# A change to a kernel

A Trainium2 kernel in Tile. Each change is traced through the code before it is run; then its result is given, and at the end why.

## The inputs

From the reference program:

~~~python
D_MODEL = 1024
BATCH = 1
SEQ = 512
DEPTH = 1
HEAD_DIM = 64
A_Q_HEADS = 8
A_KV_HEADS = 2
A_WINDOW = 128
B_GROUPS = ((128, 1), (512, 4), (2048, 16))
B_HEADS_PER_GROUP = 8
A_WIDTH = A_Q_HEADS * HEAD_DIM
B_WIDTH = B_HEADS_PER_GROUP * HEAD_DIM
N_BRANCHES = 2
N_BUCKETS = 32
MAX_DISTANCE = 1024
REL_HEADS = A_Q_HEADS + len(B_GROUPS) * B_HEADS_PER_GROUP
PROJ_SIZES = (A_WIDTH, A_KV_HEADS * HEAD_DIM, A_KV_HEADS * HEAD_DIM,
              len(B_GROUPS) * B_WIDTH, len(B_GROUPS) * B_WIDTH, len(B_GROUPS) * B_WIDTH,
              A_WIDTH, B_WIDTH, N_BRANCHES * D_MODEL)
IN_WIDTH = sum(PROJ_SIZES)
EPS = 1e-6
NEG_INF = -1e30
DEPTH_2 = 2
D_MIX = D_MODEL
A_HEADS = 4
A_WIDTH_2 = A_HEADS * HEAD_DIM
A_CHUNK = 128
B_HEADS = 8
B_DK = 64
B_DV = 64
B_WIDTH_2 = B_HEADS * B_DV
B_CONV = 4
B_CHUNK = 64
C_HEADS = 4
C_DK = 32
C_DV = 64
C_KEY = C_HEADS * C_DK
C_WIDTH = C_HEADS * C_DV
C_RANK = 16
C_TAU = 16.0
C_CHUNK = 64
D_FF = 2816
EPS_2 = 1e-5
def setup_inputs(seed=0):
    out = dict(first_inputs(seed))
    for name, value in second_inputs(seed + 1).items():
        if name != "x":
            out[name + "_2"] = value
    return out
def setup_inputs(seed=0):
    import zlib
    import numpy as np
    out = dict(_drawn_inputs(seed))
    spreads = {}
    factors = {'norm_gain': 8.0,
     'q_norm_a': 8.0,
     'k_norm_a': 8.0,
     'q_norm_b': 8.0,
     'k_norm_b': 8.0,
     'sink_a': 8.0,
     'b_merge': 8.0,
     'sgu_ln_g_2': 8.0,
     'sgu_ln_b_2': 58.326,
     'sgu_b_2': 3.52,
     'gdn_norm_g_2': 2.719,
     'gla_gate_up_2': 3.661,
     'gla_gate_b_2': 8.0,
     'gla_norm_g_2': 5.053}
    for name, (base, spread) in spreads.items():
        noise = np.random.default_rng([zlib.crc32(name.encode()), seed]).standard_normal(out[name].shape)
        drawn = base * np.exp(spread * noise) if base else spread * noise
        out[name] = jnp.asarray(drawn.astype(out[name].dtype))
    for name, factor in factors.items():
        out[name] = (out[name] * factor).astype(out[name].dtype)
    return out
~~~

## The kernel

This version passes the check below. Parts that the changes do not touch are left out, as marked.

~~~python
import math
from contextlib import ExitStack
import numpy as np
import concourse.bass as bass
import concourse.tile as tile
from concourse import mybir
from concourse.masks import make_identity
from concourse._compat import with_exitstack
F32 = mybir.dt.float32
F32R = mybir.dt.float32r
BF16 = mybir.dt.bfloat16
AF = mybir.ActivationFunctionType
ALU = mybir.AluOpType
AX = mybir.AxisListType
PSUM = bass.MemoryType.PSUM
DRAM = bass.MemoryType.DRAM
T = 512
D = 1024
NT = 4
NEG = -1e30
ALPHA = (2.0 * 2) ** 0.25
BIAS_SPECS = (
# ... lines 23 to 27 left out
def _t5_bucket(rel):
    half, max_exact = 16, 8
    ret = (rel > 0).astype(np.int64) * half
    n = np.abs(rel)
    nf = np.maximum(n, max_exact).astype(np.float32)
    large = max_exact + (np.log(nf / np.float32(max_exact)) / np.float32(math.log(1024 / max_exact))
                         * np.float32(half - max_exact)).astype(np.int32)
    large = np.minimum(large, half - 1)
    return ret + np.where(n < max_exact, n, large)
def _onehot():
    oh = np.zeros((64, 4, 512), np.float32)
    for g, (w, off, stride, lim, mult) in enumerate(BIAS_SPECS):
        for i in range(w + 127):
            rel = (w - 1 - i) + off
            if abs(rel) <= lim and rel % mult == 0:
                oh[int(_t5_bucket(np.array(rel * stride))), g, i] = 1.0
            else:
                oh[32, g, i] = 1.0
    return oh
def _pairsel():
    e = np.zeros((128, 4, 128), np.float32)
    for p in range(4):
        for j in range(2):
            e[2 * p + j, p, j * 64:(j + 1) * 64] = 1.0
    return e
# ... lines 53 to 55 left out
    same = (m // 64) == (i // 64)
# ... lines 57 to 69 left out
def _blockdiag():
    return (np.arange(128)[:, None] // 32 == np.arange(256)[None, :] // 64).astype(np.float32)
def _gather():
    g = np.zeros((128, 15, 128), np.float32)
    for m in range(15):
        for j in range(128):
            g[16 * (j // 16) + m, m, j] = 1.0
    return g
CONSTS = {"c_onehot": _onehot(), "c_pairsel": _pairsel(), "c_masks": _masks(), "c_blockdiag": _blockdiag(),
          "c_gather": _gather()}
def build(ctx, tc, A, out, stage="all"):
    nc = tc.nc
    V, S, G, PE = nc.vector, nc.scalar, nc.gpsimd, nc.tensor
    const = ctx.enter_context(tc.tile_pool(name="const", bufs=1))
    xpool = ctx.enter_context(tc.tile_pool(name="xT", bufs=1))
    ident = const.tile([128, 128], F32, name="ident")
    make_identity(nc, ident)
    mhalf = const.tile([128, 64], F32, name="mhalf")
    G.memset(mhalf, -0.5)
    xTh = xpool.tile([128, 8, T], F32R, name="xTh")
    xTl = xpool.tile([128, 8, T], F32R, name="xTl")
    uid = [0]
    def weights(es, nst, nw, side="left"):
        return pool(es, nm("w"), side), nst, nw
    def nm(s):
        uid[0] += 1
        return f"{s}{uid[0]}"
    def pool(es, name, side="left"):
        return es.enter_context(tc.tile_pool(name=name, bufs=1, side=side, reuse_waits="tile"))
    def mm(o, a, b, start=True, stop=True):
        PE.matmul(o, a, b, start=start, stop=stop)
    B = {}
    def banks(es, **n):
        B.clear()
        for name, bufs in n.items():
            B[name] = es.enter_context(tc.tile_pool(name=nm("ps" + name), bufs=bufs, space=PSUM, reuse_waits="tile"))
    def bank(name):
        return B[name].tile([128, 512], F32, tag="bank", name=nm(name))
    def mmbank():
        return bank("mm")
    def mxbank():
        return bank("mx")
    def bcast(t, n, total_shape=None):
        return t.unsqueeze(len(t.shape)).to_broadcast(list(t.shape) + [n])
    def rows(src):
        n = src.shape[-1]
        return bass.AP(tensor=src.tensor, offset=src.offset, ap=[[0, 128], [1, n]])
    def powhalf(o, i, mul, add):
        n = o.shape[-1]
        G.tensor_scalar(out=o, in0=i, scalar1=mul, scalar2=add, op0=ALU.mult, op1=ALU.add)
        G.tensor_tensor(out=o, in0=o, in1=mhalf[:, 0:n], op=ALU.pow)
    def split(hi, lo, src, eng=None):
        S.activation(hi, src, AF.Copy)
        V.tensor_sub(lo, src, hi.bitcast(F32))
    class Piece:
        def __init__(self, src, k0, nk, c0, ncol, w=None):
            wp, nst, nw = w or WP
            self.hk = nk // 2
            self.parts = []
            for h in range(2):
                r = (k0 + h * self.hk) * 128
                st = wp.tile([128, self.hk, ncol], F32, tag="wst", name=nm("wst"), bufs=nst)
                nc.sync.dma_start(st, src[r:r + self.hk * 128, c0:c0 + ncol].rearrange("(k p) c -> p k c", p=128))
                hi = wp.tile([128, self.hk, ncol], F32R, tag="wh", name=nm("wh"), bufs=nw)
                lo = wp.tile([128, self.hk, ncol], F32R, tag="wl", name=nm("wl"), bufs=nw)
                split(hi, lo, st)
                self.parts.append((hi, lo))
        def at(self, k):
            hi, lo = self.parts[k // self.hk]
            return hi[:, k % self.hk, :], lo[:, k % self.hk, :]
    WP = weights(ctx, 2, 4)
    later = []
    def flush():
        todo = later[:]
        later.clear()
        for f in todo:
            f()
    def mm3(o, ah, al, bh, bl, start, stop):
        mm(o, al, bh, start, False)
        mm(o, ah, bl, False, False)
        mm(o, ah, bh, False, stop)
    def ws_block(src, c0, nm_, sink, nk=8, xh=None, xl=None):
        xh = xTh if xh is None else xh
        xl = xTl if xl is None else xl
        for m in range(0, nm_, 2):
            g = min(2, nm_ - m)
            pc = Piece(src, 0, nk, c0 + m * 128, g * 128)
            ps = [mmbank() for _ in range(g)]
            for kh in range(0, nk, pc.hk):
                for j in range(g):
                    for k in range(kh, kh + pc.hk):
                        wh, wl = pc.at(k)
                        mm3(ps[j], wh[:, j * 128:(j + 1) * 128], wl[:, j * 128:(j + 1) * 128],
                            xh[:, k, :], xl[:, k, :], k == 0, k == nk - 1)
            flush()
            for j in range(g):
                sink(m + j, ps[j])
    def as_pieces(src, c0, ncol, nk=8):
        per = 4 if ncol > 256 else 8
        return [Piece(src, k1, min(per, nk - k1), c0, ncol) for k1 in range(0, nk, per)]
    def as_block(src, c0, ncol, sink, tok, nk=8, xh=None, xl=None, pcs=None):
        xh = xTh if xh is None else xh
        xl = xTl if xl is None else xl
        per = 4 if ncol > 256 else 8
        pcs = pcs or as_pieces(src, c0, ncol, nk)
# ... lines 175 to 185 left out
    def nat(t):
        return slice(t * 128, (t + 1) * 128)
    def perm(t):
        return slice(t, T, 4)
    def to_T(src, t):
        for h in range(2):
            half_T(src, t, h)
    def half_T(src, t, h):
        ps = mxbank()
        for j in range(4):
            PE.transpose(ps[:, j * 128:(j + 1) * 128], src[:, (4 * h + j) * 128:(4 * h + j + 1) * 128], ident)
        pv = ps.rearrange("p (k c) -> p k c", k=4)
        split(xTh[:, 4 * h:4 * h + 4, nat(t)], xTl[:, 4 * h:4 * h + 4, nat(t)], pv)
    def open_xr(side):
        A["xres"] = ExitStack()
        A["xr"] = pool(A["xres"], nm("xr"), side).tile([128, NT, D], F32, name=nm("xr"))
    def block1(ahead):
# ... lines 203 to 206 left out
        banks(esw, mm=3, mx=4, oa=1)
        dp = ctx.enter_context(tc.tile_pool(name="b1d", bufs=1, space=DRAM))
        with tc.tile_pool(name="b1n", bufs=4, side="right", reuse_waits="tile") as np_:
            gb = np_.tile([128, D], F32, tag="gb", name="gb", bufs=1)
            nc.scalar.dma_start(gb, rows(A["norm_gain"][0]))
            for t in range(NT):
                xt = np_.tile([128, D], F32, tag="xt", name=nm("xt"))
                nc.sync.dma_start(xt, A["x"][0, nat(t), :])
                hn = np_.tile([128, D], F32, tag="hn", name=nm("hn"))
                ss = np_.tile([128, 1], F32, tag="ss", name=nm("ss"))
                S.activation(hn, xt, AF.Square, accum_out=ss)
                rs = np_.tile([128, 1], F32, tag="rs", name=nm("rs"))
# ... lines 219 to 223 left out
        first = as_pieces(w_in, 0, 512)
        gq = {}
        for br in "ab":
            g = op.tile([128, 2], F32, name=f"gqk{br}")
# ... lines 228 to 230 left out
            o = op.tile([128, 1], F32, name=f"gq{br}")
# ... lines 232 to 234 left out
        sinkb = op.tile([128, 8], F32, name="sinkb")
        nc.sync.dma_start(sinkb, rows(A["sink_a"][0]))
        scr = dp.tile([4, 8, 512], F32, name="scr")
        with tc.tile_pool(name="b1b", bufs=1, side="right", reuse_waits="tile") as bp:
            oh = bp.tile([64, 4, 512], F32, name="oh")
            nc.scalar.dma_start(oh, A["c_onehot"])
            rb = bp.tile([64, 32], F32, name="rb")
            V.memset(rb[32:64], NEG)
            nc.scalar.dma_start(rb[0:32], A["rel_bias"])
            for g in range(4):
                ps = mxbank()
                mm(ps[0:8, :], rb[:, 8 * g:8 * g + 8], oh[:, g, :])
                vt = bp.tile([8, 512], F32, tag="vt", name=nm("vt"), bufs=2)
                S.activation(vt, ps[0:8, :], AF.Copy)
                nc.scalar.dma_start(scr[g], vt)
        psel = op.tile([128, 4, 128], F32R, name="psel")
        with tc.tile_pool(name="b1e", bufs=1, side="right", reuse_waits="tile") as ep:
            e32 = ep.tile([128, 4, 128], F32, name="e32")
            nc.scalar.dma_start(e32, A["c_pairsel"])
            S.activation(psel, e32, AF.Copy)
        oT = [op.tile([128, 4, T], F32, name=f"oT{g}") for g in range(4)]
        mst = [op.tile([128, 4, 8], F32, name=f"mst{g}") for g in range(4)]
        dst = [op.tile([128, 4, 8], F32, name=f"dst{g}") for g in range(4)]
        es1 = ExitStack()
        ap = pool(es1, "b1a")
        kbd = ap.tile([128, 4, 2, T], F32, name="kbd")
# ... lines 261 to 263 left out
        qT = ap.tile([128, 4, T], F32, name="qT")
        def headnorm(ps, nh, outs=None):
            w = nh * 64
            qn = ap.tile([128, 512], F32, tag="qn", name=nm("qn"), bufs=4)
            S.activation(qn[:, 0:w], ps, AF.Copy)
            sq = ap.tile([128, 512], F32, tag="sq", name=nm("sq"), bufs=1)
            S.activation(sq[:, 0:w], qn[:, 0:w], AF.Square)
            ss = ap.tile([128, 8], F32, tag="ss", name=nm("ss"), bufs=3)
            V.tensor_reduce(out=ss[:, 0:nh], in_=sq[:, 0:w].rearrange("p (h d) -> p h d", h=nh), axis=AX.X, op=ALU.add)
            rs = ap.tile([128, 8], F32, tag="rs", name=nm("rs"), bufs=3)
# ... lines 274 to 278 left out
        def group(g):
# ... lines 280 to 286 left out
            bias = ap.tile([128, 8, W], F32, tag="bias", name=nm("bias"), bufs=1)
            nc.scalar.dma_start(bias, bass.AP(tensor=scr.tensor, offset=scr.offset + g * 8 * 512,
                                              ap=[[1, 128], [512, 8], [1, W]]))
            def put_q(t, ps):
                qn = headnorm(ps, 8)
                def post():
                    tp = mxbank()
                    for p in range(4):
                        PE.transpose(tp[:, p * 128:(p + 1) * 128], qn[:, p * 128:(p + 1) * 128], ident)
                    S.activation(qT[:, :, nat(t)], tp.rearrange("a (p c) -> a p c", p=4), AF.Copy, scale=gq[br])
                later.append(post)
            v = {}
            def put_k(t, ps):
                qn = headnorm(ps, 8)
                def post():
                    tp = mxbank()
                    for p in range(4):
                        PE.transpose(tp[:, p * 128:(p + 1) * 128], qn[:, p * 128:(p + 1) * 128], ident)
                    tv = tp.rearrange("a (p c) -> a p c", p=4)
                    S.activation(kbd[0:64, :, 0, nat(t)], tv[0:64], AF.Copy)
                    V.tensor_copy(kbd[64:128, :, 1, nat(t)], tv[64:128])
                later.append(post)
            def put_v(t, ps):
                v[t] = ap.tile([128, 512], F32, tag="v", name=nm("v"), bufs=7)
                S.activation(v[t][:, 0:ps.shape[-1]], ps, AF.Copy)
            def put_kva(t, ps):
                kd = ap.tile([128, 2, 2, 64], F32, tag="kd", name=nm("kd"), bufs=2)
                headnorm(ps[:, 0:128], 2, [kd[:, :, j, :] for j in range(2)])
                def post():
                    tp = mxbank()
                    for k in range(2):
                        PE.transpose(tp[:, k * 128:(k + 1) * 128], kd[:, k].rearrange("p j d -> p (j d)"), ident)
                    tv = tp[:, 0:256].rearrange("a (p c) -> a p c", p=2)
                    S.activation(kbd[0:64, 0:2, 0, nat(t)], tv[0:64], AF.Copy)
                    V.tensor_copy(kbd[64:128, 0:2, 1, nat(t)], tv[64:128])
                later.append(post)
                put_v(t, ps[:, 128:256])
# ... lines 324 to 330 left out
            if g == 1:
                vsh = []
                for s in range(5):
                    vs = ap.tile([128, 512], F32, tag="v", name=nm("vsh"), bufs=7)
# ... lines 335 to 344 left out
            def span(t):
                if g >= 2:
                    return 0, 128, t * 128
                k0 = t * 128 + off
                return max(0, -k0), min(W, T - k0), k0
            nmx, es, ets, oacc = {}, {}, {}, {}
            def scores(t, p):
                lo, hi, k0 = span(t)
                w = hi - lo
                if p == 0:
                    nmx[t] = ap.tile([128, 8], F32, tag="nmx", name=nm("nmx"), bufs=3)
                e = es[t, p] = ap.tile([128, 2, W], F32, tag="e", name=nm("e"), bufs=4)
# ... lines 357 to 384 left out
            def chunks(t):
                lo, hi, _ = span(t)
                return (lo // 128, -(-hi // 128)) if g == 0 else (0, nchunk)
            def turn(t, p):
# ... lines 389 to 391 left out
                eTs = ets[t, p] = ap.tile([128, 2, 3, 128], F32, tag="eT", name=nm("eT"), bufs=3)
# ... lines 393 to 429 left out
        m1, d1 = (op.tile([128, 4, 8], F32, name=n) for n in ("m1", "d1"))
        for g in range(4):
            group(g)
            if g == 1:
                md = dp.tile([2, T, 8], F32, name="md")
# ... lines 435 to 438 left out
        for br, c0 in (("a", 5376), ("b", 5888)):
            gates[br] = op.tile([128, 4, T], F32, name=f"gate{br}")
            def put_gate(p, ps, br=br):
                S.activation(gates[br][:, p, :], ps, AF.Copy)
# ... lines 443 to 449 left out
        def headrows(src, g):
            ps = mxbank()
            for t in range(NT):
                PE.transpose(ps[0:8, nat(t)], src[:, t, :], ident)
            ch = cp.tile([128, T], F32R, name=f"ch{g}")
            cl = cp.tile([128, T], F32R, name=f"cl{g}")
            G.memset(ch.bitcast(F32), 0.0)
            G.memset(cl.bitcast(F32), 0.0)
            split(ch[0:8], cl[0:8], ps[0:8, :])
            chl[g] = (ch, cl)
        ea = cp.tile([128, 4, 8], F32, name="ea")
        V.tensor_tensor(out=ea, in0=sinkb.unsqueeze(1).to_broadcast([128, 4, 8]), in1=mst[0], op=ALU.subtract)
# ... lines 462 to 466 left out
        mx = cp.tile([128, 4, 8], F32, name="mxall")
        V.tensor_max(mx, mg_[1], mg_[2])
        V.tensor_max(mx, mx, mg_[3])
        den = cp.tile([128, 4, 8], F32, name="den")
# ... lines 471 to 480 left out
        bm = yp.tile([128, 16], F32, name="bm")
# ... lines 482 to 484 left out
        for br in "ab":
            yh[br] = yp.tile([128, 4, T], F32R, name=f"yh{br}")
            yl[br] = yp.tile([128, 4, T], F32R, name=f"yl{br}")
            gt = gates[br].rearrange("p k c -> p (k c)")
            S.activation(gt, gt, AF.Silu)
        def gate(br, groups):
            for p in range(4):
                y = cp.tile([128, T], F32, tag="y", name=nm("y"), bufs=3)
                for i, g in enumerate(groups):
# ... lines 494 to 498 left out
                    else:
                        o = y if i == 0 else cp.tile([128, T], F32, tag="y2", name=nm("y2"), bufs=3)
# ... lines 501 to 513 left out
        mh = mp.tile([128, 8, T], F32R, name="mh")
        ml = mp.tile([128, 8, T], F32R, name="ml")
        sgm = {}
        def merge_gates(mg):
            for b in range(2):
                def sink(m, ps, b=b):
                    i = b * 8 + mg + m
                    s = sgm[i] = yp.tile([128, T], F32, tag="sgm", name=nm("sgm"), bufs=8)
                    S.activation(s, ps, AF.Sigmoid, bias=bm[:, i:i + 1])
                ws_block(w_in, 6400 + b * 1024 + mg * 128, 2, sink)
        def merge(mg):
            def sink_a(m, ps):
                V.tensor_mul(sgm[mg + m], sgm[mg + m], ps)
            def sink_b(m, ps):
                a, b = sgm[mg + m], sgm[8 + mg + m]
                V.tensor_mul(b, b, ps)
                G.tensor_tensor(out=a, in0=a, in1=b, op=ALU.add)
                split(mh[:, mg + m, :], ml[:, mg + m, :], a)
            ws_block(A["w_branch_a"][0], mg * 128, 2, sink_a, nk=4, xh=yh["a"], xl=yl["a"])
            ws_block(A["w_branch_b"][0], mg * 128, 2, sink_b, nk=4, xh=yh["b"], xl=yl["b"])
# ... lines 534 to 544 left out
            def sink(t, ps, h=h):
                xs = xr[:, t, h * 512:(h + 1) * 512]
                V.tensor_add(xs, xs, ps)
                def post():
                    half_T(xr[:, t, :], t, h)
                    S.activation(xs, xs, AF.Copy, scale=2 * ALPHA)
                later.append(post)
# ... lines 552 to 556 left out
    def lnorm(t, po, scale, g, b, pl, done):
        xs = A["xr"][:, t, :]
        st = pl.tile([128, 4], F32, tag="lnst", name=nm("lnst"), bufs=2)
        s0, s1, nmu, rs = (st[:, i:i + 1] for i in range(4))
        hs = [slice(h * 512, (h + 1) * 512) for h in range(2)]
        for h in range(2):
            V.tensor_tensor_reduce(out=xs[:, hs[h]], in0=po(h), in1=xs[:, hs[h]], scale=scale, scalar=0.0 if h == 0 else s0,
                                   op0=ALU.add, op1=ALU.add, accum_out=s0 if h == 0 else s1)
        V.tensor_scalar(out=nmu, in0=s1, scalar1=-1.0 / D, scalar2=None, op0=ALU.mult)
        xn = pl.tile([128, D], F32, tag="lnx", name=nm("lnx"), bufs=1)
        sq = pl.tile([128, D], BF16, tag="lnq", name=nm("lnq"), bufs=1)
        S.activation(sq, xs, AF.Square, bias=nmu, accum_out=rs)
        powhalf(rs, rs, 1.0 / D, 1e-5)
        V.scalar_tensor_tensor(out=xn, in0=xs, scalar=nmu, in1=g, op0=ALU.add, op1=ALU.mult)
        for h in range(2):
            V.scalar_tensor_tensor(out=xs[:, hs[h]], in0=xn[:, hs[h]], scalar=rs, in1=b[:, hs[h]], op0=ALU.mult, op1=ALU.add)
            if done:
                done(t, h)
    def put_out(t, h):
        hc = slice(h * 512, (h + 1) * 512)
        nc.sync.dma_start(out[0, nat(t), hc], A["xr"][:, t, hc])
    def ln_rows(pl, names, l):
        o = []
        for n in names:
            r = pl.tile([128, D], F32, name=nm("lnr"))
            nc.scalar.dma_start(r, rows(A[n][l]))
            o.append(r)
        return o
    def next_tile(t, scale):
        to_T(A["xr"][:, t, :], t)
        S.activation(A["xr"][:, t, :], A["xr"][:, t, :], AF.Copy, scale=scale)
    def open_ffn(l, f, pre=None):
        es, w = pre[0:2] if pre else (ExitStack(), None)
        w = w or weights(es, 3, 5, "right")
        return es, w, [Piece(A[f"{f}_{n}_2"][l], 0, 8, 0, 256, wp) for n, wp in (("w1", w), ("w3", WP if pre else w))], []
    def hidden_tiles(pl, bufs):
        return tuple(pl.tile([128, 2, T], F32R, tag=n, name=nm(n), bufs=bufs) for n in ("hh", "hl"))
    def prod(o, pc, j, n0, n1):
        for k in range(8):
            wh, wl = pc.at(k)
            mm3(o, wh[:, j * 128:(j + 1) * 128], wl[:, j * 128:(j + 1) * 128], xTh[:, k, n0:n1],
                xTl[:, k, n0:n1], k == 0, k == 7)
    def act(sa, pa, pb, oh, ol):
        S.activation(sa, pa, AF.Silu)
        V.tensor_mul(sa, sa, pb)
        split(oh, ol, sa)
    def hidden_half(pl, pre, n0, bufs):
        if not pre[3]:
            pre[3].extend(hidden_tiles(pl, bufs))
        hh, hl = pre[3]
        ab = [mmbank().rearrange("p (j n) -> p j n", j=2) for _ in range(2)]
        for i in range(2):
            for j in range(2):
                prod(ab[i][:, j, :], pre[2][i], j, n0, n0 + 256)
        sa = pl.tile([128, T], F32, tag="sa", name=nm("sa"), bufs=min(bufs, 2)).rearrange("p (j n) -> p j n", j=2)
        act(sa, ab[0], ab[1], hh[:, :, n0:n0 + 256], hl[:, :, n0:n0 + 256])
    def ffn(l, f, ln, pre, ahead=None, scale=None):
# ... lines 614 to 618 left out
        banks(esf, mm=3, mx=5)
        fp = pool(esf, nm("ffn"), "right")
        g, b = ln_rows(fp, (ln + "_g_2", ln + "_b_2"), l)
        def hidden(c):
# ... lines 623 to 628 left out
            for j in range(2):
# ... lines 630 to 632 left out
                act(fp.tile([128, T], F32, tag="sa", name=nm("sa"), bufs=2), ab[0], ab[1], hh[:, j, :], hl[:, j, :])
# ... lines 634 to 663 left out
    def hview(ap_, h):
        return ap_.rearrange("p (h d) -> p h d", h=h)
    def mixer(l, pre, ahead=None, scale=None):
        w = A["w_in_2"][l]
        esw = ExitStack()
        banks(esw, mm=3, gd=3, fl=2)
        B["mx"] = B["fl"]
        es0 = ExitStack()
        dp = es0.enter_context(tc.tile_pool(name=nm("mixd"), bufs=1, space=DRAM))
        od = dp.tile([T, 2, 256], F32, name=nm("od"))
        xd = dp.tile([T, D], F32, name=nm("xd"))
        yd = dp.tile([T, D], F32, name=nm("yd"))
# ... lines 676 to 678 left out
        M = pool(es0, nm("mix"))
        mk = M.tile([128, 2, 128], F32, name=nm("mk"))
# ... lines 681 to 683 left out
        def gates_(n):
            return M.tile([128, NT, 8], F32, name=nm(n))
# ... lines 686 to 688 left out
        C = pool(esc, nm("mixc"), "right")
        es1 = ExitStack()
        P1 = pool(es1, nm("mixa"))
        mk1 = P1.tile([128, 4, 128], F32, name=nm("mk"))
        nc.scalar.dma_start(mk1, A["c_masks"][:, 0:4])
        tri, ch0, ch1, triu = (mk1[:, i] for i in range(4))
        def flat(a):
            return a.rearrange("p t c -> p (t c)")
        def softplus_neg(o, z):
            V.scalar_tensor_tensor(out=o, in0=z, scalar=-1.0, in1=z, op0=ALU.mult, op1=ALU.min)
            S.activation(o, o, AF.Exp)
            S.activation(o, o, AF.Ln, bias=1.0)
        msc = P1.tile([128, NT, 800], F32, name=nm("msc"))
        def put0(t, ps):
            S.activation(msc[:, t, 0:512], ps, AF.Copy)
        def put1(t, ps):
            S.activation(msc[:, t, 512:800], ps, AF.Copy)
        as_block(w, 2560, 512, put0, nat, pcs=pre)
        as_block(w, 3072, 288, put1, nat)
        dtb = P1.tile([128, 2, 8], F32, name=nm("dtb"))
# ... lines 709 to 712 left out
        V.tensor_scalar(out=beta, in0=beta, scalar1=1.0, scalar2=None, op0=ALU.add)
        V.reciprocal(beta, beta)
        zd = P1.tile([128, NT, 8], F32, name=nm("zd"))
        V.tensor_tensor(out=zd, in0=msc[:, :, 8:16], in1=dtb[:, 0:1, :].to_broadcast([128, NT, 8]), op=ALU.add)
        softplus_neg(flat(lg), flat(zd))
        V.scalar_tensor_tensor(out=flat(lg), in0=flat(zd), scalar=0.0, in1=flat(lg), op0=ALU.max, op1=ALU.add)
        V.scalar_tensor_tensor(out=lg, in0=lg, scalar=-1.0, in1=dtb[:, 1:2, :].to_broadcast([128, NT, 8]),
                               op0=ALU.mult, op1=ALU.mult)
        ps = bank("fl")
        mm(ps[:, 0:32], tri, flat(lg))
        S.activation(flat(eg), ps[:, 0:32], AF.Exp)
        ps = bank("fl")
# ... lines 725 to 730 left out
        gtv = gts.rearrange("q t (a p) -> q t a p", a=2)
# ... lines 732 to 737 left out
        gup = P1.tile([16, 128], F32, name=nm("gup"))
        nc.scalar.dma_start(gup, A["gla_gate_up_2"][l])
        gbr = P1.tile([128, 128], F32, name=nm("gbr"))
        nc.scalar.dma_start(gbr, rows(A["gla_gate_b_2"][l]))
        gng = P1.tile([128, 64], F32, name=nm("gng"))
        nc.scalar.dma_start(gng, rows(A["gla_norm_g_2"][l]))
        bd = P1.tile([128, 256], F32, name=nm("bd"))
        nc.scalar.dma_start(bd, A["c_blockdiag"])
        qb = P1.tile([128, NT, 4, 128], F32, name=nm("qb"))
# ... lines 747 to 749 left out
        def g1(n, *shape):
            return P1.tile([128, *shape], F32, name=nm("gl" + n))
        def g2(n, *shape, bufs=2):
            return P1.tile([128, *shape], F32, tag=f"gl{n}", name=nm("gl" + n), bufs=bufs)
        ps = bank("fl")
        for t in range(NT):
            PE.transpose(ps[0:16, nat(t)], cg[:, t], ident)
        glT = P1.tile([16, T], F32, name=nm("glT"))
        S.activation(glT, ps[0:16, :], AF.Copy)
        ps = bank("fl")
# ... lines 760 to 762 left out
        V.tensor_tensor(out=zl, in0=ps.rearrange("p (t c) -> p t c", t=NT), in1=gbr.unsqueeze(1).to_broadcast([128, NT, 128]),
                        op=ALU.add)
        softplus_neg(flat(la), flat(zl))
        V.scalar_tensor_tensor(out=flat(la), in0=flat(zl), scalar=0.0, in1=flat(la), op0=ALU.min, op1=ALU.subtract)
        eb, ei, es = zl, g1("ei", NT, 128), g1("es", NT, 128)
        gtc = g1("gtc", NT, 2)
        ps = bank("fl")
        mm(ps, tri, flat(la))
        S.activation(flat(eb), ps, AF.Exp, scale=1.0 / 16)
        S.activation(flat(ei), ps, AF.Exp, scale=-1.0 / 16)
        ps = bank("fl")
        mm(ps, suf, flat(la))
        S.activation(flat(es), ps, AF.Exp, scale=1.0 / 16)
        ps = bank("fl")
# ... lines 777 to 779 left out
        V.scalar_tensor_tensor(out=eb, in0=eb, scalar=32 ** -0.5, in1=cq, op0=ALU.mult, op1=ALU.mult)
# ... lines 781 to 797 left out
        for t in range(NT):
# ... lines 799 to 806 left out
            V.tensor_tensor(out=kv, in0=pk.rearrange("p (a c) -> p a c", a=2),
                            in1=bd.unsqueeze(1).to_broadcast([128, 2, 256]), op=ALU.mult)
            po = bank("fl")
            for h in range(4):
                mm(po[:, h * 64:(h + 1) * 64], pt[:, h, :], cv[:, t, h * 64:(h + 1) * 64])
            for a in range(2):
                if st is not None:
                    mm(po[a * 64:(a + 1) * 64, 256:512], qdT[:, t * 128 + a * 64:t * 128 + a * 64 + 64], st)
                if 2 * t + a < 7:
                    if st is None:
                        st = kv[:, a, :]
                    else:
                        sn = g2("st", 256, bufs=3)
                        V.scalar_tensor_tensor(out=sn, in0=st, scalar=gtc[:, t, a:a + 1], in1=kv[:, a, :],
                                               op0=ALU.mult, op1=ALU.add)
                        st = sn
            S.activation(og[:, t], po[:, 0:256], AF.Copy)
            r0 = 64 if t == 0 else 0
            V.tensor_add(og[r0:128, t], og[r0:128, t], po[r0:128, 256:512])
        S.activation(cr, cr, AF.Silu)
        G.tensor_tensor(out=cr.rearrange("p t (h d) -> p t h d", h=4), in0=cr.rearrange("p t (h d) -> p t h d", h=4),
# ... lines 828 to 830 left out
        ss = g1("ss", 16)
        V.tensor_reduce(out=ss, in_=hview(sq, 16), axis=AX.X, op=ALU.add)
        powhalf(ss, ss, 1.0 / 64, 1e-5)
        V.tensor_tensor(out=hview(flat(og), 16), in0=hview(flat(og), 16), in1=bcast(ss, 64), op=ALU.mult)
        V.tensor_mul(og, og, cr)
        nc.scalar.dma_start(od[:, 1, :].rearrange("(t p) c -> p t c", p=128), og)
        ws = P1.tile([128, 4, 128], F32, name=nm("ws"))
        nc.scalar.dma_start(ws, A["sgu_w_2"][l].rearrange("h i j -> i h j"))
        ps = bank("fl")
        for h in range(4):
            PE.transpose(ps[:, h * 128:(h + 1) * 128], ws[:, h, :], ident)
        V.tensor_tensor(out=ws, in0=ps.rearrange("p (h c) -> p h c", h=4),
                        in1=triu.unsqueeze(1).to_broadcast([128, 4, 128]), op=ALU.mult)
        sb4 = P1.tile([4, 128], F32, name=nm("sb4"))
        nc.scalar.dma_start(sb4, A["sgu_b_2"][l])
        ps = bank("fl")
        PE.transpose(ps[:, 0:4], sb4, ident[0:4, 0:4])
        sbT = P1.tile([128, 4], F32, name=nm("sbT"))
        S.activation(sbT, ps[:, 0:4], AF.Copy)
        lgr = P1.tile([128, 2, 256], F32, name=nm("lgr"))
        nc.scalar.dma_start(lgr[:, 0, :], rows(A["sgu_ln_g_2"][l]))
        nc.scalar.dma_start(lgr[:, 1, :], rows(A["sgu_ln_b_2"][l]))
        aa = P1.tile([128, NT, 512], F32, name=nm("aa"))
        def put_a(t, ps):
            S.activation(aa[:, t], ps, AF.Copy)
# ... lines 856 to 858 left out
        mv = P1.tile([128, NT, 2], F32, name=nm("amv"))
        rs = P1.tile([128, NT], F32, name=nm("ars"))
# ... lines 861 to 865 left out
        for t in range(NT):
            V.scalar_tensor_tensor(out=av[:, t], in0=av[:, t], scalar=mv[:, t, 0:1], in1=lgr[:, 0, :], op0=ALU.subtract, op1=ALU.mult)
            V.scalar_tensor_tensor(out=av[:, t], in0=av[:, t], scalar=rs[:, t:t + 1], in1=lgr[:, 1, :], op0=ALU.mult, op1=ALU.add)
        for h in range(4):
            hc = slice(h * 64, h * 64 + 64)
            pz = bank("fl")[:, 0:256].rearrange("p (t d) -> p t d", t=NT)
            mm(pz, ws[:, h, :], av[:, :, hc])
            V.scalar_tensor_tensor(out=au[:, :, hc], in0=pz, scalar=sbT[:, h:h + 1], in1=au[:, :, hc],
                                   op0=ALU.add, op1=ALU.mult)
        nc.scalar.dma_start(od[:, 0, :].rearrange("(t p) c -> p t c", p=128), au)
        es1.close()
        cw48 = C.tile([48, 128], F32, name=nm("cw48"))
        nc.scalar.dma_start(cw48, A["gdn_conv_w_2"][l].rearrange("k (c p) -> (k c) p", p=128))
        ps = bank("fl")
        PE.transpose(ps[:, 0:48], cw48, ident[0:48, 0:48])
        cw = C.tile([128, 4, 12], F32, name=nm("cw"))
        S.activation(cw.rearrange("p k c -> p (k c)"), ps[:, 0:48], AF.Copy)
        gng2 = M.tile([128, 1], F32, name=nm("gng2"))
# ... lines 884 to 886 left out
        def put_qkv(kind, p, ps):
            if kind == 3:
                if p % 2 == 0:
                    zs[p // 2] = (M if p else C).tile([128, 2, T], F32, name=nm("zs"))
                S.activation(zs[p // 2][:, p % 2], ps, AF.Silu)
                return
            c = kind * 4 + p
            y = C.tile([128, T], F32, tag="cy", name=nm("cy"), bufs=3)
            S.activation(y, ps, AF.Copy, scale=cw[:, 3, c:c + 1])
            for k in (2, 1, 0):
                d = 3 - k
                V.scalar_tensor_tensor(out=y[:, d:T], in0=ps[:, 0:T - d], scalar=cw[:, k, c:c + 1], in1=y[:, d:T],
                                       op0=ALU.mult, op1=ALU.add)
            S.activation(y, y, AF.Silu)
            def post():
                tp = bank("fl")
                for t in range(NT):
                    PE.transpose(tp[:, nat(t)], y[:, nat(t)], ident)
                tv = tp.rearrange("a (t j d) -> a t j d", t=NT, j=2)
                if kind == 2:
                    vk[p] = C.tile([128, NT, 2, 2, 64], F32, tag="vk", name=nm("vk"), bufs=3)
                    V.tensor_tensor(out=vk[p][:, :, :, 0, :], in0=tv,
                                    in1=beta[:, :, 2 * p:2 * p + 2].unsqueeze(3).to_broadcast([128, NT, 2, 64]), op=ALU.mult)
                    return
                o = C.tile([128, NT, 2, 64], F32, tag="tk", name=nm("tk"), bufs=4)
                S.activation(o, tv, AF.Square)
                ss = C.tile([128, 8], F32, tag="css", name=nm("css"), bufs=2)
                V.tensor_reduce(out=ss, in_=o.rearrange("a t j d -> a (t j) d"), axis=AX.X, op=ALU.add)
                powhalf(ss, ss, 1.0, 1e-6)
                V.tensor_tensor(out=o, in0=tv, in1=ss.rearrange("a (t j) -> a t j", j=2).unsqueeze(3).to_broadcast([128, NT, 2, 64]),
                                op=ALU.mult)
                (qtok if kind == 0 else ktok)[p] = o
            later.append(post)
        es3 = ExitStack()
        P3 = pool(es3, nm("mixs"))
        es2 = ExitStack()
        P2 = pool(es2, nm("mixb"))
        gth = P2.tile([128, 15, 128], F32, name=nm("gth"))
        nc.scalar.dma_start(gth, A["c_gather"])
        mvz = P2.tile([128, NT, 2, 2, 2, 64], F32, name=nm("mvz"))
        for t in range(NT):
            G.memset(mvz[:, t], 0.0)
        ms32s = [P2.tile([128, 8, 128], F32, name=nm("ms32")) for _ in range(2)]
        y32s = [P2.tile([128, 8, 128], F32, name=nm("y32")) for _ in range(2)]
        ssts = [[P3.tile([128, 128], F32, name=nm("sst")) for _ in range(2)] for _ in range(2)]
        us = [P3.tile([128, NT, 128], F32, name=nm("u")) for _ in range(2)]
        for i in range(2):
            for a in (ms32s[i], y32s[i], *ssts[i]):
                G.memset(a, 0.0)
        def t2(n):
            return P2.tile([128, NT, 2, 64], F32, tag="t2", name=nm(n), bufs=5)
        def sm(n, wd):
            return P2.tile([128, 8, wd], F32, tag=f"sm{wd}", name=nm(n), bufs=6)
        def t3(n, tag, shape, bufs=2):
            return P3.tile(shape, F32, tag=tag, name=nm(n), bufs=bufs)
        def units(a):
            return a.rearrange("p t j d -> p (t j d)")
        wT, qT, ub, kd, PT = {}, {}, {}, {}, {}
        def heads(p):
            hs = slice(2 * p, 2 * p + 2)
            k, q, ms32, y32 = ktok[p], qtok[p], ms32s[p % 2], y32s[p % 2]
            wT[p], qT[p] = t3("wT", "wT", [128, T]), t3("qT", "qT", [128, T])
            ub[p], kd[p] = t3("ub", "ub", [128, NT, 2, 64]), t3("kd", "kd", [128, NT, 2, 2, 64])
            c64 = [128, NT, 2, 64]
            def perhead(a):
                return a[:, :, hs].unsqueeze(3).to_broadcast(c64)
            def overhead(a):
                return a.unsqueeze(1).unsqueeze(1).to_broadcast(c64)
            lgm = t2("lgm")
            E = PT[p] = t3("PT", "PT", [128, NT, 2, 64], 4)
            V.tensor_tensor(out=lgm, in0=overhead(mle), in1=perhead(lg), op=ALU.mult)
            ps = bank("gd")
            mm(ps, suf, units(lgm))
            S.activation(units(E), ps, AF.Exp)
# ... lines 961 to 966 left out
            for src in (k, bk, q):
                tp = bank("gd")
                for t in range(NT):
                    PE.transpose(tp[:, nat(t)], src[:, t].rearrange("p j d -> p (j d)"), ident)
# ... lines 971 to 982 left out
            for t in range(0, NT, 2):
                kq = bank("gd").rearrange("a (t w j c) -> a t w j c", t=2, w=2, j=2)
                for i in range(2):
                    for a in range(2):
                        r = slice(64 * a, 64 * a + 64)
                        mm(kq[r, i].rearrange("a w j c -> a (w j c)"), kT[:, (t + i) * 128 + 64 * a:(t + i) * 128 + 64 * a + 64],
                           mvz[:, t + i, a].rearrange("a w j d -> a (w j d)"))
                us_ = slice(2 * t, 2 * t + 4)
                for qd_ in range(4):
                    r = slice(32 * qd_, 32 * qd_ + 32)
                    c = slice(32 * (qd_ % 2), 32 * (qd_ % 2) + 32)
                    V.tensor_tensor(out=mw[r, us_, :].rearrange("a (t j) c -> a t j c", j=2), in0=kq[r, :, 0, :, c],
                                    in1=E[r, t:t + 2, :, c], op=ALU.mult)
                for qd_ in (0, 2):
                    r = slice(32 * qd_, 32 * qd_ + 32)
                    r2 = slice(32 * qd_ + 32, 32 * qd_ + 64)
                    V.tensor_tensor(out=ms32[r, us_, r2].rearrange("a (t j) c -> a t j c", j=2), in0=kq[r, :, 0, :, 32:64],
                                    in1=E[r, t:t + 2, :, 32:64], op=ALU.mult)
# ... lines 1001 to 1003 left out
            V.tensor_scalar(out=mc, in0=mw[:, :, 0:16], scalar1=even, scalar2=None, op0=ALU.mult)
            V.scalar_tensor_tensor(out=mc, in0=mw[:, :, 16:32], scalar=odd, in1=mc, op0=ALU.mult, op1=ALU.add)
            ms16 = sm("ms16", 32)
            G.memset(ms16[:, :, 0:16], 0.0)
# ... lines 1008 to 1014 left out
            for a in range(2):
                G.tensor_tensor(out=kd[p][:, :, a], in0=k, in1=perhead(ekd2[a]), op=ALU.mult)
            for m0 in range(0, 15, 4):
                ms = range(m0, min(15, m0 + 4))
                gps = bank("gd")
                gv = {m: gps[:, (m - m0) * 128:(m - m0 + 1) * 128].rearrange("a (h s) -> a h s", h=8) for m in ms}
                for m in ms:
# ... lines 1022 to 1033 left out
            V.transpose(tw.rearrange("a h c -> a (h c)"), yw.rearrange("a h c -> a (h c)"))
            pv = bank("gd")[:, 0:256].rearrange("a (h c) -> a h c", h=8)
            for u in range(8):
                for qd_ in range(4):
                    r = slice(32 * qd_, 32 * qd_ + 32)
                    mm(pv[r, u, :], ms16[r, u, :], tw[r, u, :])
            fw = sm("fw", 32)
            S.activation(fw, pv, AF.Copy)
            yield 1
            pv = bank("gd")[:, 0:256].rearrange("a (h c) -> a h c", h=8)
            for u in range(8):
                for qd_ in range(4):
                    r = slice(32 * qd_, 32 * qd_ + 32)
                    mm(pv[r, u, :], fw[r, u, :], yw[r, u, :])
            for qd_ in range(4):
                r = slice(32 * qd_, 32 * qd_ + 32)
                V.tensor_tensor(out=y32[r, :, r], in0=yw[r], in1=pv[r], op=ALU.subtract)
            yield 1
            vs = P2.tile([128, 8, 2, 64], F32, tag="vs", name=nm("vs"), bufs=2)
            fs = vks.rearrange("a t j w d -> a (t j) w d")
            wk = t2("wk")
            for lhs, rhs, o in ((y32, fs, vs), (ms32, vs, fs), (y32, fs, None)):
                for hh in range(2):
                    pv = bank("gd")
                    for i in range(4):
                        u = hh * 4 + i
                        mm(pv[:, i * 128:(i + 1) * 128], lhs[:, u, :], rhs[:, u].rearrange("a w d -> a (w d)"))
                    h4 = slice(hh * 4, hh * 4 + 4)
                    if o is not None:
                        S.activation(o[:, h4].rearrange("a u w d -> a (u w d)"), pv, AF.Copy)
# ... lines 1064 to 1068 left out
                    yield 1
            for src, dst_ in ((wk, wT[p]), (q, qT[p])):
                tp = bank("gd")
                for t in range(NT):
                    PE.transpose(tp[:, nat(t)], src[:, t].rearrange("a j d -> a (j d)"), ident)
# ... lines 1074 to 1076 left out
        def scan(p):
            sst, u = ssts[p % 2], us[p % 2]
            for t in range(NT):
                G.memset(u[64:128, t], 0.0)
            for n in range(8):
                t, a = n // 2, n % 2
                if n % 4 == 0 and p % 2 == 0:
                    pos[p // 2, n // 4] = bank("fl")
                po = pos[p // 2, n // 4]
                c0 = (p % 2) * 256 + (t % 2) * 128
                first, last = p % 2 == 0 and n % 4 < 2, p % 2 == 1 and n % 4 > 1
                r = slice(64 * a, 64 * a + 64)
                tk = slice(64 * n, 64 * n + 64)
                so, sn = sst[n % 2], sst[(n + 1) % 2]
                ps = bank("gd")
                ubt = ub[p][r, t].rearrange("a j d -> a (j d)")
                if n == 0:
                    V.tensor_copy(u[r, t], ubt)
                else:
                    mm(ps[r, 0:128], wT[p][:, tk], so)
                    V.tensor_tensor(out=u[r, t], in0=ubt, in1=ps[r, 0:128], op=ALU.subtract)
                    mm(po[r, c0:c0 + 128], qT[p][:, tk], so, first, False)
                yield 1
                if n < 7:
                    mm(ps[:, 128:256], kd[p][:, t, a].rearrange("a j d -> a (j d)"), u[:, t])
                    for j in range(2):
                        q = slice(64 * j, 64 * j + 64)
                        pq = ps[q, 128 + 64 * j:192 + 64 * j]
                        if n > 0:
                            V.scalar_tensor_tensor(out=sn[q, q], in0=so[q, q], scalar=gtv[q, t, a, p:p + 1], in1=pq,
                                                   op0=ALU.mult, op1=ALU.add)
                        else:
                            V.tensor_copy(sn[q, q], pq)
                for j in range(2):
                    c = slice(64 * j, 64 * j + 64)
                    mm(po[r, c0 + 64 * j:c0 + 64 * j + 64], PT[p][r, t, j, :], u[r, t, c], first and n == 0 and j == 0, last and j == 1)
                yield 1
                if n % 4 == 3 and p % 2 == 1:
                    outputs(p // 2, t // 2)
        def outputs(b, h):
            po = pos[b, h]
            o = t3("o", "o", [128, 4, 2, 64], 1)
            S.activation(units(o), po, AF.Square)
            ss = t3("oss", "oss", [128, 8])
            V.tensor_reduce(out=ss, in_=o.rearrange("a t j d -> a (t j) d"), axis=AX.X, op=ALU.add)
            powhalf(ss, ss, 1.0 / 64, 1e-5)
            def scaled():
                V.tensor_tensor(out=o.rearrange("a t j d -> a (t j) d"), in0=po.rearrange("a (u d) -> a u d", d=64),
                                in1=bcast(ss, 64), op=ALU.mult)
                later.append(turned)
            def turned():
                tp = bank("fl")
                for i in range(4):
                    PE.transpose(tp[:, nat(i)], o[:, i].rearrange("a j d -> a (j d)"), ident)
                hc = slice(h * 256, h * 256 + 256)
                z = zs[b][:, :, hc]
                V.scalar_tensor_tensor(out=z, in0=tp.rearrange("a (w c) -> a w c", w=2), scalar=gng2, in1=z,
                                       op0=ALU.mult, op1=ALU.mult)
                ks = slice(2 + 2 * b, 4 + 2 * b)
                split(xTh[:, ks, hc], xTl[:, ks, hc], z)
            later.append(scaled)
        def weave(*gens, fill=None, every=1, start=0):
            gens, n = list(gens), 0
            while gens:
# ... lines 1141 to 1143 left out
                n += 1
                if fill is not None and n > start and n % every == 0:
                    next(fill, 0)
                if n % 3 == 2:
# ... lines 1148 to 1150 left out
            flush()
        def qkvz(kinds, m0, m1):
            for kind in kinds:
                ws_block(w, (512, 1024, 1536, 2048)[kind] + m0 * 128, m1 - m0,
                         lambda m, ps, kind=kind: put_qkv(kind, m0 + m, ps))
        wo = A["w_out_2"][l]
        def wout(ks, pcs, t, h):
            po = mmbank()
            hc = slice(h * 512, (h + 1) * 512)
            for k in ks:
                wh, wl = pcs[k - k % 2].at(k % 2)
                mm3(po, xTh[:, k, nat(t)], xTl[:, k, nat(t)], wh[:, hc], wl[:, hc], k == ks[0], k == ks[-1])
            return po
        def pieces(ks):
            return {k: Piece(wo, k, 2, 0, 1024) for k in ks[::2]}
        def ac():
            for t in range(NT):
                oa = C.tile([128, 4, 128], F32, tag="cy", name=nm("oa"), bufs=3)
                nc.scalar.dma_start(oa.rearrange("p k c -> p (k c)"), od[nat(t)].rearrange("t a c -> t (a c)"))
                ps = mmbank()
                for i in range(4):
                    PE.transpose(ps[:, i * 128:(i + 1) * 128], oa[:, i], ident)
# ... lines 1173 to 1175 left out
                yield 1
            ks = (0, 1, 6, 7)
            pcs = pieces(ks)
            for t in range(NT):
                for h in range(2):
                    po = wout(ks, pcs, t, h)
                    hc = slice(h * 512, (h + 1) * 512)
                    ya = C.tile([128, 512], F32, tag="cy", name=nm("ya"), bufs=3)
                    nc.scalar.dma_start(ya, xd[nat(t), hc])
                    V.tensor_add(ya, ya, po)
                    nc.scalar.dma_start(yd[nat(t), hc], ya)
                    yield 1
# ... lines 1188 to 1198 left out
        for t in range(NT):
            nc.scalar.dma_start(xr[:, t, :], yd[nat(t), :])
        pcs = pieces((2, 3))
        def pairs01():
            for t in range(2, NT):
                for h in range(2):
                    po = wout((2, 3), pcs, t, h)
                    xs = xr[:, t, h * 512:(h + 1) * 512]
                    V.tensor_add(xs, xs, po)
                    yield 1
        weave(scan(2), scan(3), fill=pairs01(), every=3, start=4)
        flush()
        g, b = ln_rows(P4, ("ln2_g_2", "ln2_b_2"), l)
        pcs.update(pieces((4, 5)))
        nxt = ahead() if ahead else None
        B["mx"] = B["mm"]
        for t in range(NT):
            po = [wout((4, 5) if t >= 2 else (2, 3, 4, 5), pcs, t, h) for h in range(2)]
            if t in (1, 3) and ahead:
                next_tile(t - 1, scale)
            lnorm(t, lambda h: po[h], 1.0, g, b, P4, None if ahead else put_out)
            if t == 1 and ahead:
                next_tile(1, scale)
                B["mx"] = B["fl"]
# ... lines 1223 to 1230 left out
    A = dict(A)
# ... lines 1232 to 1234 left out
    runs = {"f": lambda l, *a: ffn(l, "ffn1", "ln1", *a), "g": lambda l, *a: ffn(l, "ffn2", "ln3", *a), "m": mixer}
    def opener(i):
        return lambda *a: opens[order[i][0][0]](order[i][1], *a)
# ... lines 1238 to 1245 left out
def blocks_kernel(ctx: ExitStack, tc: tile.TileContext, args, out):
    build(ctx, tc, args, out)
_INS = ['x', 'norm_gain', 'w_in', 'q_norm_a', 'k_norm_a', 'q_norm_b', 'k_norm_b', 'sink_a', 'rel_bias', 'w_branch_a',
# ... lines 1249 to 1252 left out
def kernel(**inputs):
    import concourse.bacc as bacc
    from concourse.bass_utils import run_bass_kernel_spmd
    nc = bacc.Bacc("TRN2", target_bir_lowering=False, num_devices=1)
    arrays, args = {}, {}
    for name in _INS + list(CONSTS):
        a = np.ascontiguousarray(CONSTS[name] if name in CONSTS else inputs[name])
        arrays[f"in_{name}_dram"] = a
        args[name] = nc.dram_tensor(f"in_{name}_dram", a.shape, mybir.dt.from_np(a.dtype), kind="ExternalInput").ap()
    out = nc.dram_tensor("out_0_dram", (1, T, D), F32, kind="ExternalOutput").ap()
# ... lines 1263 to 1267 left out
~~~

## The check

Each version is built for the chip and then run in the instruction-level simulator with its race detector on. The run must end, and the outputs must be finite and agree with the reference within bounds. A version can fail by a data race, a semaphore race, a deadlock, NaN or inf, wrong values, a read of memory that it has not written, or a refusal by the build. The simulator fills memory that was never written with NaN and refuses most reads of bytes that still belong to an earlier tile. Tile gives a tile its slot at its first write; tiles of one tag take their slots in the order in which the code first writes them, while other ready work may be reordered; a deadlock over slots is found when the kernel is built. The race detector takes semaphore waits and drains, with what follows from them, as order. Queue order serves between TensorE's matmuls and transposes, except in the row-tile case below; on another engine it does not order a compute instruction's write after an earlier compute instruction's read, whatever the distance. It also counts as data races, when nothing orders them, two engines on one PSUM bank and 32-partition quadrant, reads included; two matmuls from different row tiles of one tiling mode into one bank and quadrant; and two Pool instructions in which different Q7 cores both read or both write the same 16 partitions, the cores being counted from each operand's start partition. A wait on an engine's compute instruction covers its earlier compute instructions. Most reads of SBUF or PSUM bytes last written under another tensor's name are refused, padding included.

## Change 1, to the kernel above

~~~diff
--- before.py
+++ after.py
@@ -928,10 +928,10 @@
             G.memset(mvz[:, t], 0.0)
         ms32s = [P2.tile([128, 8, 128], F32, name=nm("ms32")) for _ in range(2)]
         y32s = [P2.tile([128, 8, 128], F32, name=nm("y32")) for _ in range(2)]
-        ssts = [[P3.tile([128, 128], F32, name=nm("sst")) for _ in range(2)] for _ in range(2)]
+        ssts = [[P3.tile([128, 64], F32, name=nm("sst")) for _ in range(2)] for _ in range(2)]
         us = [P3.tile([128, NT, 128], F32, name=nm("u")) for _ in range(2)]
         for i in range(2):
-            for a in (ms32s[i], y32s[i], *ssts[i]):
+            for a in (ms32s[i], y32s[i]):
                 G.memset(a, 0.0)
         def t2(n):
             return P2.tile([128, NT, 2, 64], F32, tag="t2", name=nm(n), bufs=5)
@@ -1093,20 +1093,23 @@
                 if n == 0:
                     V.tensor_copy(u[r, t], ubt)
                 else:
-                    mm(ps[r, 0:128], wT[p][:, tk], so)
+                    for j in range(2):
+                        q = slice(64 * j, 64 * j + 64)
+                        mm(ps[r, q], wT[p][q, tk], so[q])
                     V.tensor_tensor(out=u[r, t], in0=ubt, in1=ps[r, 0:128], op=ALU.subtract)
-                    mm(po[r, c0:c0 + 128], qT[p][:, tk], so, first, False)
+                    for j in range(2):
+                        q = slice(64 * j, 64 * j + 64)
+                        mm(po[r, c0 + 64 * j:c0 + 64 * j + 64], qT[p][q, tk], so[q], first and j == 0, False)
                 yield 1
                 if n < 7:
-                    mm(ps[:, 128:256], kd[p][:, t, a].rearrange("a j d -> a (j d)"), u[:, t])
                     for j in range(2):
                         q = slice(64 * j, 64 * j + 64)
-                        pq = ps[q, 128 + 64 * j:192 + 64 * j]
-                        if n > 0:
-                            V.scalar_tensor_tensor(out=sn[q, q], in0=so[q, q], scalar=gtv[q, t, a, p:p + 1], in1=pq,
-                                                   op0=ALU.mult, op1=ALU.add)
-                        else:
-                            V.tensor_copy(sn[q, q], pq)
+                        mm(ps[q, 128:192], kd[p][:, t, a, j, :], u[:, t, q])
+                    if n > 0:
+                        V.scalar_tensor_tensor(out=sn, in0=so, scalar=gtv[:, t, a, p:p + 1], in1=ps[:, 128:192],
+                                               op0=ALU.mult, op1=ALU.add)
+                    else:
+                        V.tensor_copy(sn, ps[:, 128:192])
                 for j in range(2):
                     c = slice(64 * j, 64 * j + 64)
                     mm(po[r, c0 + 64 * j:c0 + 64 * j + 64], PT[p][r, t, j, :], u[r, t, c], first and n == 0 and j == 0, last and j == 1)
@@ -1154,8 +1157,8 @@
                 ws_block(w, (512, 1024, 1536, 2048)[kind] + m0 * 128, m1 - m0,
                          lambda m, ps, kind=kind: put_qkv(kind, m0 + m, ps))
         wo = A["w_out_2"][l]
-        def wout(ks, pcs, t, h):
-            po = mmbank()
+        def wout(ks, pcs, t, h, name="mm"):
+            po = bank(name)
             hc = slice(h * 512, (h + 1) * 512)
             for k in ks:
                 wh, wl = pcs[k - k % 2].at(k % 2)
@@ -1213,7 +1216,7 @@
         nxt = ahead() if ahead else None
         B["mx"] = B["mm"]
         for t in range(NT):
-            po = [wout((4, 5) if t >= 2 else (2, 3, 4, 5), pcs, t, h) for h in range(2)]
+            po = [wout((4, 5) if t >= 2 else (2, 3, 4, 5), pcs, t, h, "mm" if t < 2 else "gd") for h in range(2)]
             if t in (1, 3) and ahead:
                 next_tile(t - 1, scale)
             lnorm(t, lambda h: po[h], 1.0, g, b, P4, None if ahead else put_out)
~~~

### Trace

1. Hunks in order.
- Hunk 1: each `sst` tile in P3 shrinks from [128,128] to [128,64]; the `G.memset` of `ssts` is removed.
- Hunk 2a: `mm(ps[r,0:128], wT[:,tk], so)` becomes two matmuls, `mm(ps[r,q], wT[p][q,tk], so[q])`, into the `gd` bank `ps`.
- Hunk 2b: the `qT` matmul into the `fl` bank `po` is split the same way; start flag `first and j == 0`.
- Hunk 2c: the `kd` matmul becomes two matmuls into `ps[q,128:192]`; the state update becomes one full-height Vector instruction.
- Hunk 3: `wout` takes a pool name.
- Hunk 4: tiles t=2,3 of the final `wout` use the `gd` pool.

2. Is `sst` read before it is written, now that the memset is gone? For n=0, `so, sn = sst[0], sst[1]`. The branch `if n == 0` runs only `V.tensor_copy(u[r,t], ubt)` and never reads `so`. Then `V.tensor_copy(sn, ps[:,128:192])` writes all 128×64 of sst[1]. For n=1, so=sst[1] (written) and sn=sst[0], written whole by the `scalar_tensor_tensor`. For n=6, so=sst[0] and sn=sst[1]. For n=7, so=sst[1] is read and no update follows. Every read has a full earlier write under the same name. The removed memsets were Pool writes that only the old block-diagonal reads waited on.

3. Is `ps[:,128:192]` fully written? j=0 writes partitions 0:64 and j=1 writes partitions 64:128, both in columns 128:192. lhsT `kd[p][:,t,a,j,:]` is [128,64] and rhs `u[:,t,q]` is [128,64], so K=128, M=64, N=64. At a=0, `u[64:128,t]` comes from `G.memset(u[64:128,t], 0.0)` at the top of `scan`, and `u[0:64,t]` from the copy or the subtract. The bytes read are therefore defined.

4. Do those two `kd` matmuls conflict with each other? Both operands start at partition 0 with 128 rows, so they share the row position. The outputs fall in quadrants 0-1 and 2-3, which makes them different column tiles on disjoint partitions. Both have start=True and overwrite without accumulating. This pair is clean.

5. Values of the state. The old `pq = ps[q,128+64j:192+64j]` was kd_j.T @ u_j, the diagonal block, and the new `ps[q,128:192]` is that same product. `gtv[:,t,a,p:p+1]` over 128 partitions is the union of the two `gtv[q,...]` slices. The update has one PSUM input; `so` and the pointer scalar both start at partition 0. It is legal and equal in value. The old wT.T @ blockdiag(so) has, in columns q, wT[q,tk].T @ S_j, which the split computes. The arithmetic matches.

6. Tile positions of hunk 2a. Take p=0, n=1: t=0, a=1, r=64:128, tk=64:128.
- j=0: `mm(ps[64:128,0:64], wT[0:64,64:128], so[0:64])`. K=64, M=64, operands start at partition 0.
- j=1: `mm(ps[64:128,64:128], wT[64:128,64:128], so[64:128])`. K=64, M=64, operands start at partition 64.

The Trainium skill, "TensorE: Matmul & The Clock Gate", says the row of the tile position is the partition where lhsT and rhs start, and the column is where the output starts. So j=0 is tile (0,64) and j=1 is tile (64,64). They have the same 64×64 tiling mode and different row tiles. Both write the single [128,512] tile `ps = bank("gd")`, which is one 2 KiB bank, in partitions 64:128, quadrants 2 and 3. Columns 0:64 and 64:128 are disjoint.

7. Do disjoint columns make the pair safe? The Trainium skill, "PSUM — Partial Sum Buffer", says different row tiles may not access the same bank at the same time and that software has to synchronise them. It reports that two such TensorE writes into one bank and quadrant raise the collision error. The check names this case as a data race and excludes row tiles from TensorE queue order.

8. Does anything order the two? They are adjacent in the code, inside `for j in range(2)`, with nothing traced between them. j=1 needs `so[64:128]` and `wT[64:128]`. `so` was written whole by one Vector copy at n=0, the same instruction j=0 waits for, so that wait says nothing about j=0 completing. The reader `V.tensor_tensor(out=u[r,t], ..., in1=ps[r,0:128])` comes after both. Tile gives these two TensorE instructions on one bank queue order only, and no semaphore from j=0 to j=1 is written. The pair is unordered.

9. Other trips. For n=2, r=0:64: tiles (0,0) and (64,0) into quadrants 0-1 of a new `gd` bank, the same conflict. For n=7, r=64:128, as in step 6. It occurs for all n≥1 of every `scan(p)`, in both layers.

10. Why do the unchanged small matmuls not conflict? In `mm(pv[r,u,:], ms16[r,u,:], tw[r,u,:])` each row tile writes only its own quadrant r. In the `PT` matmuls both j use operand partitions r and output partitions r, so every quadrant of `po` sees one row tile from them. The new splits are the first printed lines where different row tiles of one tiling mode write the same output quadrant.

11. Hunk 2b repeats the pattern in `po`. At n=1, p=0: `po[64:128,0:64]` from row tile 0 and `po[64:128,64:128]` from row tile 64. The j=0 write is also followed by `PT` matmuls from row tile 64 in the same quadrants. Those wait on the Vector write of `u[r,t]`, which does not wait on the `qT` matmuls traced after it. This is a second race site.

12. Written-bits in `po`. At p=0, n=1, `first` is true: j=0 clears quadrants 2-3 and overwrites columns 0:64. j=1 has start False, finds clear bits and overwrites 64:128. `PT` then accumulates. At n=2, c0=128, quadrants 0-1 were cleared by the n=0 `PT` start, so both overwrite. At n=4 and n=5 a fresh bank starts the same way. For odd p, columns 256:512 are still clear, given the interleaving in `weave`, which is partly left out and unchanged. The flags give correct sums.

13. Hunks 3 and 4. `B["gd"]` exists from `banks(esw, mm=3, gd=3, fl=2)`, and no PSUM is added. t=2 takes two `gd` slots after the scans have released theirs. t=3 takes the third and waits for one from t=2, freed by `V.tensor_tensor_reduce` in `lnorm(2)`, which depends only on t=2's matmuls. No cycle forms, and `mm` pressure drops.

14. Weighing. The initialisation, shapes, flags and slot counts all close. The fault is the row-tile pair of steps 6 to 9, present on every schedule and first met at `scan(0)`, n=1, in `ps`; the `po` pair follows. The build should accept the operands, since partitions 0 and 64 are valid tile positions. The forecast is a data race reported as a PSUM bank conflict between two matmuls from different row tiles.

Verdict before the run: it fails with a data race (chance of passing: 6 in 100).

### Result

The version failed with a data race.

~~~text
PsumBankConflict: PSUM bank conflict (core 0): PE WRITE(fl1681_9507) and the earlier PE WRITE(fl1681_9507) both use PSUM bank 6, partitions 64-95, and nothing orders them: the earlier instruction is PE instruction #5554 and engine PE is only synchronized with PE instructions through #5538. PSUM collision: two Tensor Engine matmuls from different row tiles (stationary operands at SBUF partitions 0 and 64, tiling mode 64x64) write the same PSUM bank quadrant (partitions 64-127 and 64-127) without ordering. The PE array runs different row tiles of one tiling mode concurrently; on trn2 this is NRT error 1004 (PSUM_COLLISION) at 4 or more fp32 columns per matmul and silently wrong sums at 1-2 columns.
Prior Instruction I-9628 :  PE Matmult out=[dt.float32@fl1681_9507_set+32768:[[512, 64], [1, 64]]] in=[dt.float32@sst1476_8276_set:[[64, 64], [1, 64]], dt.float32@qT1524_8556_set+64:[[512, 64], [1, 64]]] start_tensor_calc=True stop_tensor_calc=False tile_size=(64, 64) tile_position=(0, 64) 
Current Instruction I-9629 :  PE Matmult out=[dt.float32@fl1681_9507_set+32832:[[512, 64], [1, 64]]] in=[dt.float32@sst1476_8276_set+4096:[[64, 64], [1, 64]], dt.float32@qT1524_8556_set+32832:[[512, 64], [1, 64]]] start_tensor_calc=False stop_tensor_calc=False tile_size=(64, 64) tile_position=(64, 64) 
~~~

## Trying a fix

Step 11 found this pair: fl1681_9507 is po; +32768 and +32832 are its partition 64, columns 0 and 64; sst1476_8276 is read at partitions 0 and 64. Step 6's ps pair needs the same cure: one full-height matmul over a zero-padded state.

~~~diff
--- before.py
+++ after.py
@@ -930,7 +930,8 @@
         y32s = [P2.tile([128, 8, 128], F32, name=nm("y32")) for _ in range(2)]
         ssts = [[P3.tile([128, 64], F32, name=nm("sst")) for _ in range(2)] for _ in range(2)]
+        sbds = [P3.tile([128, 128], F32, name=nm("sbd")) for _ in range(2)]
         us = [P3.tile([128, NT, 128], F32, name=nm("u")) for _ in range(2)]
         for i in range(2):
-            for a in (ms32s[i], y32s[i]):
+            for a in (ms32s[i], y32s[i], sbds[i]):
                 G.memset(a, 0.0)
         def t2(n):
@@ -1076,5 +1077,5 @@
         pos = {}
         def scan(p):
-            sst, u = ssts[p % 2], us[p % 2]
+            sst, sbd, u = ssts[p % 2], sbds[p % 2], us[p % 2]
             for t in range(NT):
                 G.memset(u[64:128, t], 0.0)
@@ -1094,11 +1095,7 @@
                     V.tensor_copy(u[r, t], ubt)
                 else:
-                    for j in range(2):
-                        q = slice(64 * j, 64 * j + 64)
-                        mm(ps[r, q], wT[p][q, tk], so[q])
+                    mm(ps[r, 0:128], wT[p][:, tk], sbd)
                     V.tensor_tensor(out=u[r, t], in0=ubt, in1=ps[r, 0:128], op=ALU.subtract)
-                    for j in range(2):
-                        q = slice(64 * j, 64 * j + 64)
-                        mm(po[r, c0 + 64 * j:c0 + 64 * j + 64], qT[p][q, tk], so[q], first and j == 0, False)
+                    mm(po[r, c0:c0 + 128], qT[p][:, tk], sbd, first, False)
                 yield 1
                 if n < 7:
@@ -1111,4 +1108,7 @@
                     else:
                         V.tensor_copy(sn, ps[:, 128:192])
+                    for j in range(2):
+                        q = slice(64 * j, 64 * j + 64)
+                        V.tensor_copy(sbd[q, q], sn[q])
                 for j in range(2):
                     c = slice(64 * j, 64 * j + 64)
~~~

Both reads now contract over all 128 partitions, so no two row tiles of one mode meet in po or ps. The compact sst, its single update and the split kd products stay. Four sst tiles plus two sbd tiles take 2048 bytes per partition, as the four wide tiles did. With one sbd per parity, each copy waits for the earlier matmuls in code order, so no cycle forms. The unproven gd slots of wout are the main remaining risk. Chance of passing: 88 in 100.

The patched version passed the check.

The run confirms that the race is gone in the simulator; the patched version was not run on a chip. The patch cures the fault but gives up the 64-row reads and the SBUF that the narrow `sst` tiles had saved, and adds copies; one `sbd` per parity makes each copy wait for that step's `qT` read. "no two row tiles of one mode meet in po" is false: the `PT` matmuls use both, in different quadrants.

## Why change 1 failed

The rule comes from the Trainium skill, "PSUM — Partial Sum Buffer": different row tiles may not use one bank at once, and software has to synchronise them. By that page a chip is harmed too: error 1004 at 4 or more fp32 columns, and these matmuls write 64. Before the change, `wT` and `qT` each used one 128-row matmul over a state with zeroed off-diagonal blocks.

The trace in hindsight. Steps 6 and 7 and the first pair of step 11 decide the case and hold. Step 14 is false in "first met at `scan(0)`, n=1, in `ps`; the `po` pair follows": the first report is the `po` pair, and no run shows why the `wT` pair was not reported before it. Step 8's "The pair is unordered", for the `wT` pair, rested on builder behaviour and stays unconfirmed. Step 2's "only the old block-diagonal reads waited on" is false, without effect on the verdict: the old `V.tensor_copy(sn[q, q], pq)` wrote over the zeroed tile and had to follow the memset too. Step 11's further claim, a race of `qT` j=0 against the `PT` matmuls, was not reported and stays unconfirmed; the patched version lacks that pair, its `qT` matmul spanning 128 rows. Step 13's "depends only on t=2's matmuls" is false, without effect on the verdict: the instruction also reads `xs`, which the DMA from `yd` and the adds in `pairs01` wrote earlier. Step 12 leaned on the partly left-out `weave`. The result settles that the build accepts the operands. The patched version keeps the `gd` choice for `wout` and the split `kd` pair, and passes, which supports steps 4 and 13.

To carry over. When a 128-row matmul over a block-diagonal operand is split into 64-row matmuls, write down each one's operand start partition and its output bank and quadrants. Different row tiles of one tiling mode that write one bank and quadrant can collide even on disjoint columns, unless something stronger than queue order, such as a semaphore wait, orders them.
